# A change to a kernel

A Trainium2 kernel in raw Bass. Each change is traced through the code before it is run; then its result is given, and at the end why.

## The inputs

From the reference program:

~~~python
D_MODEL = 1024
BATCH = 1
SEQ = 2048
DEPTH = 1
DEC_BATCH = 8
DEC_SEQ = 4
PAST_LEN = 16384
PAGE_SIZE = 128
D_MIX = D_MODEL
CONV_CH = D_MIX // 2
CONV_WIDTH = 31
CONV_GROUPS = 4
MLSTM_HEADS = 4
MLSTM_WIDTH = D_MIX - CONV_CH
MLSTM_HEAD_DIM = MLSTM_WIDTH // MLSTM_HEADS
MLSTM_CHUNK = 64
D_FF = ((8 * D_MODEL // 3 + 127) // 128) * 128
FFN_CONV_WIDTH = 3
PLE_DIM = 256
EPS = 1e-6
OFF_Q = 2 * CONV_CH
OFF_K = OFF_Q + MLSTM_WIDTH
OFF_V = OFF_K + MLSTM_WIDTH
OFF_O = OFF_V + MLSTM_WIDTH
OFF_I = OFF_O + MLSTM_WIDTH
OFF_F = OFF_I + MLSTM_HEADS
IN_COLS = OFF_F + MLSTM_HEADS
kernel_name = "hymba_conformer_mlstm_convffn_step"
_drawn_inputs = setup_inputs
def setup_inputs(seed: int = 0) -> dict:
    key = jax.random.key(seed)
    ks = jax.random.split(key, 32)
    nrm = jax.random.normal
    f32 = jnp.float32
    def gain(kk, n):
        return 1.0 + 0.05 * nrm(kk, (DEPTH, n), f32)
    return {
        "x_prompt": nrm(ks[0], (BATCH, SEQ, D_MODEL), f32),
        "x_sample": nrm(ks[1], (DEC_BATCH, DEC_SEQ, D_MODEL), f32),
        "p_prompt": nrm(ks[2], (DEPTH, BATCH, SEQ, PLE_DIM), f32),
        "p_sample": nrm(ks[3], (DEPTH, DEC_BATCH, DEC_SEQ, PLE_DIM), f32),
        "state_conv_mix": 0.5 * nrm(ks[4], (DEPTH, DEC_BATCH, CONV_WIDTH - 1, CONV_CH), f32),
        "state_mlstm_C": 0.3 * nrm(ks[5], (DEPTH, DEC_BATCH, MLSTM_HEADS, MLSTM_HEAD_DIM, MLSTM_HEAD_DIM), f32),
        "state_mlstm_n": 0.5 * jnp.abs(nrm(ks[6], (DEPTH, DEC_BATCH, MLSTM_HEADS, MLSTM_HEAD_DIM), f32)),
        "state_mlstm_m": nrm(ks[7], (DEPTH, DEC_BATCH, MLSTM_HEADS), f32),
        "state_conv_ffn": nrm(ks[8], (DEPTH, DEC_BATCH, FFN_CONV_WIDTH - 1, 2 * D_FF), f32),
        "g_mix_pre": gain(ks[9], D_MODEL),
        "w_in": nrm(ks[10], (DEPTH, D_MODEL, IN_COLS), f32) * D_MODEL ** -0.5,
        "b_igate": 0.1 * nrm(ks[11], (DEPTH, MLSTM_HEADS), f32),
        "b_fgate": 3.0 + 0.5 * nrm(ks[12], (DEPTH, MLSTM_HEADS), f32),
        "w_conv_mix": nrm(ks[13], (DEPTH, CONV_WIDTH, CONV_CH), f32) * CONV_WIDTH ** -0.5,
        "b_conv_mix": 0.02 * nrm(ks[14], (DEPTH, CONV_CH), f32),
        "g_conv_norm": gain(ks[15], CONV_CH),
        "b_conv_norm": 0.02 * nrm(ks[16], (DEPTH, CONV_CH), f32),
        "g_mlstm_norm": gain(ks[17], MLSTM_WIDTH),
        "w_out": nrm(ks[18], (DEPTH, D_MIX, D_MODEL), f32) * D_MIX ** -0.5,
        "g_mix_post": gain(ks[19], D_MODEL),
        "g_ffn_pre": gain(ks[20], D_MODEL),
        "w_up": nrm(ks[21], (DEPTH, D_MODEL, 2 * D_FF), f32) * D_MODEL ** -0.5,
        "w_conv_ffn": nrm(ks[22], (DEPTH, FFN_CONV_WIDTH, 2 * D_FF), f32) * FFN_CONV_WIDTH ** -0.5,
        "b_conv_ffn": 0.02 * nrm(ks[23], (DEPTH, 2 * D_FF), f32),
        "w_down": nrm(ks[24], (DEPTH, D_FF, D_MODEL), f32) * D_FF ** -0.5,
        "g_ffn_post": gain(ks[25], D_MODEL),
        "g_ple": gain(ks[26], D_MODEL),
        "w_ple": nrm(ks[27], (DEPTH, PLE_DIM, D_MODEL), f32) * PLE_DIM ** -0.5,
        "w_ple_gate": nrm(ks[28], (DEPTH, D_MODEL, D_MODEL), f32) * D_MODEL ** -0.5,
    }
def setup_inputs(seed=0):
    import zlib
    import numpy as np
    out = dict(_drawn_inputs(seed))
    spreads = {}
    factors = {'b_conv_mix': 2.679, 'b_conv_norm': 4.698, 'b_conv_ffn': 3.649, 'g_ple': 23.189}
    for name, (base, spread) in spreads.items():
        noise = np.random.default_rng([zlib.crc32(name.encode()), seed]).standard_normal(out[name].shape)
        drawn = base * np.exp(spread * noise) if base else spread * noise
        out[name] = jnp.asarray(drawn.astype(out[name].dtype))
    for name, factor in factors.items():
        out[name] = (out[name] * factor).astype(out[name].dtype)
    return out
~~~

## The kernel

This version passes the check below. Parts that the changes do not touch are left out, as marked.

~~~python
from contextlib import ExitStack
import numpy as np
import concourse.bass as bass
from concourse import mybir
ALU = mybir.AluOpType
ACT = mybir.ActivationFunctionType
F32 = mybir.dt.float32
F32R = mybir.dt.float32r
BF16 = mybir.dt.bfloat16
P = 128
D = 1024
KD = D // P
SEQ, DEC_B, DEC_S = 2048, 8, 4
SAMP = DEC_B * DEC_S
TOK = SEQ + SAMP
NBLK = 5
T = TOK // NBLK
TP = T - SAMP
# ... lines 19 to 24 left out
H = 4
DF = 2816
FT = DF // P
FH = FT // 2
# ... lines 29 to 98 left out
SPLIT_ON_VECTOR = [SPLIT_NTH[u + RING] for first in (AT[False].u_dna, AT[False].u_dnb) for u in range(first, first + FH)
# ... lines 100 to 135 left out
    def __init__(self, sem, per, ring=0, unit=1):
        self.sem, self.per, self.ring, self.unit = sem, per, ring, unit
    def done(self, blk, k):
        return blk * (self.per * self.unit) + (self.ring + k) * self.unit
    def free(self, blk, j):
        return blk * (self.per * self.unit) + (j + 1) * self.unit
def hymba_layer(nc, t):
    ctx = ExitStack()
    with ctx:
# ... lines 145 to 158 left out
        mix_room = sb("mix_room", [P, 2970])
# ... lines 160 to 186 left out
        sq = temp_room[:, 0:4 * T].rearrange("p (r t) -> p r t", r=4)
# ... lines 188 to 197 left out
        sq_sum = mix_room[:, 5 * T:6 * T]
# ... lines 199 to 245 left out
        s_sq = signal("s_sq", 40)
        s_squse = signal("s_squse", 40, ring=4)
        s_total = signal("s_total", 5)
# ... lines 249 to 287 left out
        s_cout = signal("s_cout", 0, unit=16)
# ... lines 289 to 301 left out
        s_step = signal("s_step", STEPS_DVE)
        s_astep = signal("s_astep", STEPS_ACT)
        s_end = signal("s_end", 0, unit=16)
        w_kept = nc.dram_tensor("w_kept", [UNITS, P, 2 * KD * P], F32, kind="Internal").ap()
        n_const, n_late = 2, 6
        assert n_const + n_late == len(t["consts"])
        state_homes = (("up_dec", up_dec[:, :, :, :, :]), ("a_dec", a_dec[:, :, :, 0:CW - 1]))
        block = ctx.enter_context(nc.Block())
        @block.sync
        def _(sp):
            homes = {"vecs": vecs[:, :], "ident": ident[:, :]}
            late_homes = {"sel": sel[:, :, :], "reset": reset[:, :, :], "mask": out_room[:, 0:2 * T],
                          "w_gates": out_room[:, 2 * T:2 * T + KD * P], "b_gates": b_gates, "m_dec0": m_dec0}
            sp.dma_start(x_next_a, t["x"][0, :, 0:4]).then_inc(s_xna.sem, 16)
            sp.dma_start(x_next_b, t["x"][0, :, 4:8]).then_inc(s_xnb.sem, 16)
            for name, home in homes.items():
                sp.dma_start(home, t["consts"][name]).then_inc(s_const.sem, 16)
            def split_done(r):
                u = split_at(r)
                sp.wait_ge(s_w[u % RING].sem, s_w[u % RING].done(0, u // RING + 1))
            def load_raw(r):
                if r >= RAW:
                    split_done(r - RAW)
                sp.dma_start(w_raw[:, r % RAW, :], t["w_units"][source_of(split_at(r), False)]).then_inc(
                    s_raw[r % RAW].sem, 16)
            def keep(r):
                split_done(r)
                u = split_at(r)
                sp.dma_start(w_kept[source_of(u, False)], w[:, u % RING, :, :].bitcast(F32).rearrange("p s e -> p (s e)")).then_inc(
                    s_kept[u % RING].sem, 16)
            def kept(u):
                sp.wait_ge(s_kept[u % RING].sem, 16 * stores_before(u))
            def used(blk, last, u):
                back = UNITS if u < FRONT else 0
                ends, parts, _ = UNIT_ENDS[last and not back]
                if u + back in parts:
                    sp.wait_ge(s_part.sem, s_part.done(blk, parts[u] + 1))
                else:
                    sp.wait_ge(s_proj.sem, s_proj.done(blk, ends[u + back][0] - back + 1))
            def load_split(blk, last, u):
                used(blk, last, u - RING)
                sp.dma_start(w[:, u % RING, :, :].bitcast(F32).rearrange("p s e -> p (s e)"), w_kept[source_of(u, last)]).then_inc(
                    s_w[u % RING].sem, 16)
            for r in range(RAW):
                load_raw(r)
            for name, home in late_homes.items():
                sp.dma_start(home, t["consts"][name]).then_inc(s_late.sem, 16)
            for r in range(RAW, SPLITS):
                load_raw(r)
                keep(r - RAW)
                for u in range(split_at(r - RAW) + 1, split_at(r - RAW + 1)):
                    kept(u)
                    slot, stores = stores_until(source_of(u, False))
                    sp.wait_ge(s_kept[slot].sem, 16 * stores)
                    load_split(0, False, u)
            for r in range(SPLITS - RAW, SPLITS):
                keep(r)
            for u in range(FRONT + UNITS, FRONT + UNITS + RING):
                kept(u)
            with sp.Fori(1, NBLK - 1) as blk:
                for u in range(FRONT, FRONT + UNITS):
                    load_split(blk, False, u)
            for u in range(FRONT, UNITS):
                load_split(NBLK - 1, True, u)
            sp.wait_ge(s_fin.sem, s_fin.done(NBLK - 1, KD))
            ends = [(t["conv_mix_p"], a_ext[:, :, TP:TP + CW - 1]), (t["conv_mix_s"], a_dec[:, :, :, DEC_S:]),
                    (t["c_p"], c_carry[:, :, :]), (t["m_out"], m_row[:, 1:T + 1]),
                    (t["up_p"], up_tail[:, :, :, :]), (t["up_s"], up_dec[:, :, :, :, :])]
            for dst, src in ends:
                sp.dma_start(dst, src).then_inc(s_end.sem, 16)
            sp.wait_ge(s_end.sem, 16 * len(ends))
            sp.wait_ge(s_yout.sem, s_yout.done(NBLK - 1, 1))
            sp.wait_ge(s_cout.sem, 16 * H)
        @block.gpsimd
        def _(pool):
            def low_part(n, r):
                slot = split_at(r) % RING
                pool.wait_ge(s_hi.sem, n + 1)
                nc.gpsimd.tensor_tensor(w[:, slot, 1, :], w_raw[:, r % RAW, :], w[:, slot, 0, :].bitcast(F32),
                                        ALU.subtract).then_inc(s_w[slot].sem, 16)
# ... lines 382 to 387 stand in the diff
            pe.sem_inc(s_squse.sem, s_squse.ring)
            pe.wait_ge(s_setup.sem, SETUP)
            def split_product(dst, w_hi, w_lo, a_hi, a_lo, first, last):
                mm(dst, w_hi, a_hi, start=first, stop=False)
                mm(dst, w_hi, a_lo, start=False, stop=False)
                return mm(dst, w_lo, a_hi, start=False, stop=last)
            def group(blk, last, g, act, ready=None, part=None, then=None):
                    blocks = blocks_of(g, last)
                    if part is None or part[0] == 0:
                        pe.wait_ge(s_evac.sem, s_evac.free(blk, g))
                    seen = None if part is None or part[0] == 0 else blocks[part[0] - 1][0]
                    for n in range(*(part or (0, len(blocks)))):
                        u, b = blocks[n]
                        if u != seen:
                            pe.wait_ge(s_w[u % RING].sem, s_w[u % RING].done(blk, u // RING + 1))
                            seen = u
                        if ready:
                            ready(n)
                        cols = slice(b * P, b * P + P)
                        ins = split_product(proj[g % 2][:, 0:T], w[:, u % RING, 0, cols], w[:, u % RING, 1, cols],
                                            act[:, n, 0, :], act[:, n, 1, :], n == 0, n == len(blocks) - 1)
                        if (g, n) in UNIT_ENDS[last][2]:
                            ins.then_inc(s_part.sem, 1)
                        if n == len(blocks) - 1:
                            ins.then_inc(s_proj.sem, 1)
                        elif not last and g == G_EARLY + EARLY - 1:
                            ins.then_inc(s_hread.sem, 1)
                        if then and n in then:
                            then[n]()
            def norm_total(blk, n, sums=m4):
                pe.wait_ge(s_squse.sem, s_squse.done(blk, 8 * n + 8))
                for c in range(NCH):
                    ins = mm(sums[0:LC, c:c + 1], sq_sum[:, c * LC:(c + 1) * LC], ones[:, 0:1], start=(c == 0),
                             stop=True, skip_group_check=True)
                ins.then_inc(s_total.sem, 1)
            def norm_spread(blk, n, bank=m3):
                    pe.wait_ge(s_rstd.sem, s_rstd.done(blk, n + 1))
                    for c in range(NCH):
                        ins = nc.tensor.transpose(bank[:, c * LC:(c + 1) * LC], rstd[0:LC, c:c + 1].to_broadcast((LC, P)),
                                                  ident[0:LC, 0:LC])
                    ins.then_inc(s_rb.sem, 1)
            def gates(then=None):
                    for k in range(KD):
                        ins = split_product(m0[0:GATES, 0:T], wg[:, 0, k, :], wg[:, 1, k, :], h[:, k, 0, :], h[:, k, 1, :],
                                            k == 0, k == KD - 1)
                        if k == KD - 1:
                            ins.then_inc(s_gates.sem, 1)
                        if then and k in then:
                            then[k]()
            def two_groups(blk, last, g, act, ready):
                for n in range(KD):
                    group(blk, last, g, act, ready, (n, n + 1))
                    group(blk, last, g + 1, act, None, (n, n + 1))
            norm_total(0, 0, sums=m5)
            norm_spread(0, 0, bank=m2)
            for i in range(FRONT):
                group(0, False, i, h, (lambda n: pe.wait_ge(s_h.sem, s_h.done(0, n + 1))) if i == 0 else None)
                if i == EARLY - 1:
                    pe.wait_ge(s_ready.sem, 3)
                    gates()
            def program(blk, last):
                L = LL if last else LC
                def wait_h(m):
                    return lambda n: pe.wait_ge(s_h.sem, s_h.done(blk, 8 * m + n + 1))
                def row_columns():
                    pe.wait_ge(s_row.sem, s_row.done(blk, 1))
                    for c in range(NCH):
                        ins = nc.tensor.transpose(m0[0:L, c * 96:(c + 1) * 96], stack[0:96, c * L:(c + 1) * L],
                                                  ident[0:96, 0:96])
                    if last:
                        ins = nc.tensor.transpose(m0[0:SAMP, 384:480], stack[0:96, TP:T], ident[0:96, 0:96])
                    ins.then_inc(s_rowT.sem, 1)
                def conv_to_tokens(c):
                    pe.wait_ge(s_conv.sem, s_conv.done(blk, c + 1))
                    if c:
                        pe.wait_ge(s_ctok.sem, s_ctok.done(blk, c))
                    for n in range(NCH):
                        ins = nc.tensor.transpose(m5[0:LC, n * P:(n + 1) * P], cv[:, c, n * LC:(n + 1) * LC],
                                                  ident[:, :])
                    ins.then_inc(s_t1.sem, 1)
# ... lines 468 to 559 left out
                n_next, n_mix, n_ffn, n_post, n_ple = (None, 1, 2, 3, 4) if last else (1, 2, 3, 4, 5)
# ... lines 561 to 565 left out
                for i in range(KD):
                    then = None
                    if not last and i == 2:
                        then = {5: lambda: norm_total(blk, n_next, sums=m5)}
                    elif not last and i == 3:
                        then = {2: lambda: norm_spread(blk, n_next, bank=m2)}
# ... lines 572 to 613 left out
            for blk in range(NBLK):
                program(blk, blk == NBLK - 1)
        @block.scalar
        def _(act):
# ... lines 618 to 638 left out
            def square(blk, n, i, src):
                act.wait_ge(s_squse.sem, s_squse.free(blk, 8 * n + i))
                fn(sq[:, i % 4, :], src, ACT.Square).then_inc(s_sq.sem, 1)
            def root(blk, n, sums=m4, total=None):
                act.wait_ge(s_total.sem, s_total.done(blk, total))
# ... lines 644 to 692 left out
            def program(blk, last, split=False):
                L = LL if last else LC
                at = AT[last]
                n_next, n_mix, n_ffn, n_post, n_ple = (None, 1, 2, 3, 4) if last else (1, 2, 3, 4, 5)
# ... lines 697 to 734 left out
                def head_a(i):
                    act.wait_ge(s_a.sem, s_a.done(blk, i + 1))
                    if last:
                        if i:
                            act.wait_ge(s_cout.sem, 16 * i)
# ... lines 740 to 751 left out
                def head_c(i):
# ... lines 753 to 757 left out
                    if i == H - 1 and not last:
                        act.dma_start(x_next_b, t["x"][blk + 1, :, 4:8]).then_inc(s_xnb.sem, 16)
                        act.wait_ge(s_xna.sem, s_xna.done(blk, 2))
                        for k in range(4):
                            square(blk, n_next, k, x_next(k))
                    if last:
# ... lines 764 to 767 left out
                        act.dma_start(t["c_s"][i], c_dec).then_inc(s_cout.sem, 16)
# ... lines 769 to 791 left out
                if not last:
                    act.wait_ge(s_xnb.sem, s_xnb.done(blk, 2))
                    for k in range(4, KD):
                        square(blk, n_next, k, x_next(k))
                for i in range(KD):
# ... lines 797 to 801 left out
                    if not last:
                        if i == 1:
                            root(blk, n_next, m5, 2)
# ... lines 805 to 823 left out
                root(blk, n_mix, total=2 if last else 3)
# ... lines 825 to 832 left out
                root(blk, n_ffn, total=3 if last else 4)
# ... lines 834 to 865 left out
                for half, (up, down) in enumerate(((at.g_upa, at.g_dna), (at.g_upb, at.g_dnb))):
                    first = half * FH
                    for j in range(first, first + FH):
                        up_pair(j, up + 2 * (j - first))
                        if j > first:
                            high_f(j - 1)
                    gelu(first + FH - 1)
# ... lines 873 to 876 left out
                    high_f(first + FH - 1)
# ... lines 878 to 904 left out
                    kind, i = FIN[n]
                    src = projected(blk, at.g_fin + n)
                    if kind == "ple":
                        act.wait_ge(s_xres.sem, s_xres.done(blk, KD + i + 1))
                        fn(ple_t[:, i, :], src, ACT.Copy).then_inc(s_evac.sem, 1)
                    else:
                        if i >= 2:
                            act.wait_ge(s_fin.sem, s_fin.done(blk, i - 1))
                        fn(sig_t[:, i % 2, :], src, ACT.Sigmoid).then_inc(s_evac.sem, 1)
                    split_next(blk, split, at.g_fin + n)
                root(blk, n_post, total=4 if last else 5)
                front(EARLY)
                act.wait_ge(s_p.sem, s_p.done(blk, 1))
                fn(f[:, KD:KD + PLE, 0, :], p_raw, ACT.Copy).then_inc(s_phi.sem, 1)
                if last:
                    for i in range(KD):
                        ple_squares([i])
                        finish(i)
                    root(blk, n_ple, total=5)
                    ple_high(range(KD))
                else:
                    ple_squares([0])
                    front(EARLY + 1)
                    ple_squares(range(1, 4))
                    front(EARLY + 2)
                    ple_squares(range(4, 7))
                    front(EARLY + 3)
                    ple_squares([7])
                    root(blk, n_ple, total=6)
                    for i in range(KD):
                        finish(i)
                        ple_high([i])
                    gate_rows(blk, 1)
                for n in range(KD, len(FIN)):
                    finish(n)
                for half in range(2):
                    act.wait_ge(s_fin.sem, s_fin.done(blk, 4 * half + 4))
                    act.dma_start(t["y"][blk, :, 4 * half:4 * half + 4],
                                  x[:, 4 * half:4 * half + 4, :]).then_inc(s_yout.sem, 16)
            program(0, False, split=True)
            for blk in range(1, NBLK - 1):
                program(blk, False)
            program(NBLK - 1, True)
        @block.vector
        def _(dve):
            v = nc.vector
            dve.sem_inc(s_gluuse.sem, s_gluuse.ring)
            dve.sem_inc(s_fconv.sem, s_fconv.ring)
            for dst, value in ((a_ext[:, :, T:], 0.0), (m_row[:, :], 0.0), (c_carry[:, :, :], 0.0),
                               (up_tail[:, :, :, :], 0.0), (stack[:, :], 0.0), (ones[:, :], 1.0), (eps, EPS),
                               (ln_mv, 0.0), (small[0:H, 72:84], 0.0)):
                v.memset(dst, value).then_inc(s_setup.sem, 1)
            dve.wait_ge(s_const.sem, 16 * n_const)
            dve.wait_ge(s_setup.sem, SETUP)
            def late_setup():
                dve.wait_ge(s_late.sem, 16 * n_late)
                v.tensor_copy(ident_b[:, :], ident[:, :]).then_inc(s_ready.sem, 1)
                v.tensor_copy(mask_b[:, :, :], out_room[:, 0:2 * T].rearrange("p (n t) -> p n t", n=2)).then_inc(s_ready.sem, 1)
                dve.wait_ge(s_gate_hi.sem, 1)
                v.tensor_tensor(wg[:, 1, :, :], w_gates[:, :, 0:GATES], wg[:, 0, :, :].bitcast(F32),
                                ALU.subtract).then_inc(s_ready.sem, 1)
            def program(blk, last, next_last=False, first=False, opening=False):
                L = LL if last else LC
                step = [0]
                at = AT[last]
                n_next, n_mix, n_ffn, n_post, n_ple = (None, 1, 2, 3, 4) if last else (1, 2, 3, 4, 5)
                hf_next, hf_ffn, hf_ple = (None, 1, 2) if last else (1, 2, 3)
                m_next, m_ffn, m_again, m_ple = (None, 1, None, 2) if last else (1, 2, 3, 4)
                before = 0 if first else STEPS_FIRST + (0 if opening else STEPS_OPENING) + (step3[0] - STEPS_DVE if last else 0)
                def mark(ins):
                    ins.then_inc(s_step.sem, 1)
                    step[0] += 1
                    return step[0]
                def after(n):
                    dve.wait_ge(s_step.sem, s_step.done(blk, before + n))
                def link(ins):
                    after(mark(ins))
                def col(name, i):
                    return vecs[:, VEC[name] + i:VEC[name] + i + 1]
                def inverse_root(n):
# ... lines 985 to 990 stand in the diff
                        dve.wait_ge(s_sq.sem, s_sq.done(blk, 8 * n + i + 1))
                        if i > 1:
                            dve.wait_ge(s_squse.sem, s_squse.done(blk, 8 * n + i))
                        v.tensor_tensor(sq_sum, sq[:, 0, :] if i == 1 else sq_sum, sq[:, i % 4, :],
                                        ALU.add).then_inc(s_squse.sem, 2 if i == 1 else 1)
                def low_h(m, i, dst, src):
                    dve.wait_ge(s_hhi.sem, s_hhi.done(blk, 8 * m + i + 1))
                    v.tensor_tensor(dst[:, i, 1, :], src, dst[:, i, 0, :].bitcast(F32),
                                    ALU.subtract).then_inc(s_h.sem, 1)
                def scaled(m, gain, i):
                    if i >= 4:
                        dve.wait_ge(s_h.sem, s_h.done(blk, 8 * m + i - 3))
                    v.scalar_tensor_tensor(hf[:, i % 4, :], x[:, i, :], col(gain, i), m3[:, 0:T], ALU.mult,
                                           ALU.mult).then_inc(s_hf.sem, 1)
                def normalise_first(n, m, gain, count):
                    dve.wait_ge(s_rb.sem, s_rb.done(blk, n + 1))
                    for i in range(count):
                        scaled(m, gain, i)
                def normalise_rest(m, gain, dst, count):
                    for i in range(KD):
                        low_h(m, i, dst, hf[:, i % 4, :])
                        if i + count < KD:
                            scaled(m, gain, i + count)
                def normalise_next(m, tiles):
                    for i in tiles:
                        v.scalar_tensor_tensor(x_next(i), x_next(i), col("g_mix_pre", i), m2[:, 0:T], ALU.mult,
                                               ALU.mult).then_inc(s_hf.sem, 1)
                    low_next(m, tiles)
                def low_next(m, tiles):
                    for i in tiles:
                        low_h(m, i, h, x_next(i))
                def add_residual(n, gain, n_after):
                    dve.wait_ge(s_rb.sem, s_rb.done(blk, n + 1))
                    marks = []
                    for i in range(KD + 1):
                        if i < KD:
                            marks.append(mark(v.scalar_tensor_tensor(out[:, i, :], out[:, i, :], col(gain, i),
                                                                     m3[:, 0:T], ALU.mult, ALU.mult)))
                        if i:
                            after(marks[i - 1])
                            v.tensor_tensor(x[:, i - 1, :], x[:, i - 1, :], out[:, i - 1, :],
                                            ALU.add).then_inc(s_xres.sem, 1)
                        if i >= 3:
                            sum_squares(n_after, [i - 3])
                    sum_squares(n_after, range(KD - 2, KD))
                def glu(c, lst, nth):
                    if c == 0:
                        n = mark(v.tensor_copy(a_ext[:, :, 0:CW - 1], a_ext[:, :, T:T + CW - 1]))
                        after(n)
                    dve.wait_ge(s_evac.sem, s_evac.done(blk, nth * G_EARLY + 2 * c + 2))
                    a, s = glu_v[:, c % 2, :], glu_s[:, c % 2, :]
                    if lst:
                        v.tensor_tensor(a_dec[:, c, :, CW - 1:], a[:, TP:T].rearrange("p (b r) -> p b r", r=DEC_S),
                                        s[:, TP:T].rearrange("p (b r) -> p b r", r=DEC_S), ALU.mult)
                        v.tensor_tensor(a_ext[:, c, CW - 1:CW - 1 + TP], a[:, 0:TP], s[:, 0:TP],
                                        ALU.mult).then_inc(s_gluuse.sem, 1)
                    else:
                        v.tensor_tensor(a_ext[:, c, CW - 1:], a, s, ALU.mult).then_inc(s_gluuse.sem, 1)
                def conv(pair, lst, nth, marks, taps):
                    n = TP if lst else T
                    for k in taps:
                        for c in (2 * pair, 2 * pair + 1):
                            acc, wt = cv[:, c, :], col("w_conv_mix", c * CW + k)
                            if k == 0:
                                dve.wait_ge(s_gluuse.sem, s_gluuse.done(blk, 4 * nth + c + 1))
                            else:
                                after(marks[-1 if k == CW - 1 and c % 2 else -2])
                            if lst:
                                dec = acc[:, TP:T].rearrange("p (b r) -> p b r", r=DEC_S)
                                if k == 0:
                                    v.tensor_scalar(dec, a_dec[:, c, :, k:k + DEC_S], wt, col("b_conv_mix", c),
                                                    ALU.mult, ALU.add)
                                else:
                                    v.scalar_tensor_tensor(dec, a_dec[:, c, :, k:k + DEC_S], wt, dec, ALU.mult, ALU.add)
                            if k == 0:
                                ins = v.tensor_scalar(acc[:, 0:n], a_ext[:, c, k:k + n], wt, col("b_conv_mix", c),
                                                      ALU.mult, ALU.add)
                            else:
                                ins = v.scalar_tensor_tensor(acc[:, 0:n], a_ext[:, c, k:k + n], wt, acc[:, 0:n],
                                                             ALU.mult, ALU.add)
# ... lines 1071 to 1074 left out
                def make_rows(lst, nth):
# ... lines 1076 to 1079 left out
                    if lst:
                        first = slice(TP, T, DEC_S)
                        n2 = mark(v.tensor_copy(row_t, row_f))
                        n3 = mark(v.tensor_copy(row_u, row_i))
                        n4 = mark(v.tensor_tensor(t_dec, row_f[:, first], m_dec0, ALU.add))
                        after(n4)
                        v.tensor_tensor(row_u[:, first], t_dec, row_i[:, first], ALU.max)
                        link(v.memset(row_t[:, first], -1e30))
# ... lines 1088 to 1090 left out
                    link(v.tensor_tensor_scan(m_row[:, 1:T + 1], scan_f, scan_i, m_row[:, 0:1], ALU.add, ALU.max))
                    link(v.tensor_tensor_scan(row_b, reset[:, int(lst), :], row_f, 0.0, ALU.mult, ALU.add))
# ... lines 1093 to 1096 left out
                    if lst:
                        v.tensor_tensor(stack[32:32 + H, TP:T].rearrange("p (b r) -> p b r", r=DEC_S),
                                        row_u[:, TP:T].rearrange("p (b r) -> p b r", r=DEC_S),
                                        m_dec0.unsqueeze(2).to_broadcast((H, DEC_B, DEC_S)), ALU.add)
                    v.tensor_tensor(stack[32:32 + H, 0:NCH * L].rearrange("p (c l) -> p c l", l=L),
                                    row_u[:, 0:NCH * L].rearrange("p (c l) -> p c l", l=L),
                                    m_row[:, 0:(NCH - 1) * L + 1:L].unsqueeze(2).to_broadcast((H, NCH, L)),
                                    ALU.add).then_inc(s_row.sem, 1)
                if first:
                    sum_squares(0, range(KD))
# ... lines 1107 to 1187 left out
                def head_b(i):
# ... lines 1189 to 1191 left out
                    for c in range(NCH):
                        kv = m2[:, c * E1:(c + 1) * E1] if c < 3 else m3[:, 0:E1]
                        dst = c_st[:, c + 1, :] if c < 3 else c_carry[:, i, :]
                        ins = v.scalar_tensor_tensor(dst, c_st[:, c, :], decay[:, c:c + 1], kv, ALU.mult, ALU.add)
# ... lines 1196 to 1207 left out
                def head_c(i):
                    dve.wait_ge(s_inter.sem, s_inter.done(blk, i + 1))
                    v.tensor_tensor(h_tok[0:L, i, 0:3, :], m0[0:L, 0:3 * E1].rearrange("p (c e) -> p c e", e=E1),
                                    inter[0:L, 0:3, :], ALU.add)
                    v.tensor_tensor(h_tok[0:L, i, 3, :], m1[0:L, 0:E1], inter[0:L, 3, :], ALU.add).then_inc(s_cuse.sem, 1)
                    dve.wait_ge(s_cuse.sem, s_cuse.done(blk, i + 1))
                    divide(i, 0, NCH, L)
                    if last:
                        dve.wait_ge(s_decint.sem, i + 1)
                        link(v.tensor_tensor(h_tok[0:SAMP, i, 4, :], m1[0:SAMP, 0:E1], inter[0:SAMP, 4, :], ALU.add))
# ... lines 1218 to 1220 left out
                        for src, b0, nb in ((m0, 0, 3), (m2, 3, 3), (m3, 6, 2)):
                            ins = v.tensor_tensor(c_dec[:, b0:b0 + nb, :], c_dec[:, b0:b0 + nb, :],
                                                  src[:, 0:nb * E1].rearrange("p (b e) -> p b e", e=E1), ALU.add)
# ... lines 1224 to 1226 left out
                if opening:
                    conv(1, False, 0, marks, range(CW // 2, 3 * CW // 4))
                head_b(0)
                if opening:
# ... lines 1231 to 1261 left out
                if last:
                    dve.wait_ge(s_cout.sem, 16 * H)
                if last:
                    sum_squares(n_mix, range(KD))
                else:
                    sum_squares(n_next, range(KD))
                    inverse_root(n_next)
                    dve.wait_ge(s_rb.sem, s_rb.done(blk, n_next + 1))
                    normalise_next(m_next, range(4))
                    sum_squares(n_mix, range(3))
                    normalise_next(m_next, range(4, KD))
                    sum_squares(n_mix, range(3, KD))
# ... lines 1274 to 1287 left out
                def conv_ffn(j):
# ... lines 1289 to 1292 left out
                    for k in range(3):
                        for n in range(2):
                            wt = col("w_conv_ffn", (2 - k) * 2 * FT + n * FT + j)
                            src, dst = s[:, n, 2 - k:2 - k + wide], acc[:, n, 0:wide]
                            if k == 0:
                                ins = v.tensor_scalar(dst, src, wt, col("b_conv_ffn", n * FT + j), ALU.mult, ALU.add)
                            else:
                                after(marks[n])
                                ins = v.scalar_tensor_tensor(dst, src, wt, dst, ALU.mult, ALU.add)
# ... lines 1302 to 1326 left out
                def low_part(u):
                    if not opening or SPLIT_NTH.get(u) not in SPLIT_ON_VECTOR:
# ... lines 1329 to 1341 left out
                for half, first in enumerate((0, FH)):
                    for j in range(first, first + FH):
                        if j > first:
# ... lines 1345 to 1347 left out
                        conv_next(half, range(j - first + 10 * half, j - first + 10 * half + 1))
                    gated(first + FH - 1)
                    low_f(first + FH - 1)
# ... lines 1351 to 1358 left out
                for i in range(KD):
                    dve.wait_ge(s_evac.sem, s_evac.done(blk, at.g_dnb + i + 1))
                    low_parts(at.g_dnb + i)
                    v.tensor_tensor(out[:, i, :], out[:, i, :], hf[:, i % 4, :], ALU.add).then_inc(s_dnadd.sem, 1)
# ... lines 1363 to 1366 left out
                    if i >= 4:
                        sum_squares(n_post, range(4) if i == 4 else [i - 1])
                sum_squares(n_post, [KD - 1])
# ... lines 1370 to 1384 left out
                for n, (kind, i) in enumerate(FIN):
# ... lines 1386 to 1389 left out
                    v.tensor_tensor(x[:, i, :], x[:, i, :], sig_t[:, i % 2, :], ALU.add).then_inc(s_fin.sem, 1)
                if next_last:
                    step3[0] = step[0]
                steps = STEPS_DVE + (STEPS_OPENING if opening else 0)
                assert last or next_last or step[0] == steps, f"{steps} steps are {step[0]}"
            step3 = [0]
            program(0, False, first=True)
            program(0, False, opening=True)
            for blk in range(1, NBLK - 2):
                program(blk, False)
            program(NBLK - 2, False, next_last=True)
            program(NBLK - 1, True)
# ... lines 1402 to 1406 left out
def kernel(**inputs):
# ... lines 1408 to 1410 left out
    def tokens(prompt, sample):
        rows = np.concatenate([prompt.reshape(SEQ, -1), sample.reshape(SAMP, -1)], axis=0)
        return rows.reshape(NBLK, T, -1, P).transpose(0, 3, 2, 1)
# ... lines 1414 to 1475 left out
    outs = {
        "y": (NBLK, P, KD, T), "conv_mix_p": (P, CT, CW - 1), "conv_mix_s": (P, CT, DEC_B, CW - 1),
# ... lines 1478 to 1507 left out
~~~

## The check

Each version is built for the chip and then run in the instruction-level simulator with its race detector on. The run must end, and the outputs must be finite and agree with the reference within bounds. A version can fail by a data race, a semaphore race, a deadlock, NaN or inf, wrong values, a read of memory that it has not written, or a refusal by the build. The simulator fills memory that was never written with NaN and refuses most reads of bytes that still belong to an earlier tile.

## Change 1, to the kernel above

~~~diff
--- before.py
+++ after.py
@@ -382,6 +382,18 @@
             for r in range(SPLITS):
                 if r not in SPLIT_ON_VECTOR:
                     low_part(r, r)
+            def sum_squares(blk, n, total):
+                pool.wait_ge(s_total.sem, s_total.done(blk, total - 1))
+                for i in range(1, KD):
+                    pool.wait_ge(s_sq.sem, s_sq.done(blk, 8 * n + i + 1))
+                    if i > 1:
+                        pool.wait_ge(s_squse.sem, s_squse.done(blk, 8 * n + i))
+                    nc.gpsimd.tensor_tensor(sq_sum, sq[:, 0, :] if i == 1 else sq_sum, sq[:, i % 4, :],
+                                            ALU.add).then_inc(s_squse.sem, 2 if i == 1 else 1)
+            for blk in range(1, NBLK):
+                last = blk == NBLK - 1
+                for n in range(1, 5) if last else range(2, 6):
+                    sum_squares(blk, n, n + 1)
         @block.tensor
         def _(pe):
             mm = nc.tensor.matmul
@@ -985,6 +997,8 @@
                     dve.wait_ge(s_std.sem, s_std.done(blk, n + 1))
                     v.reciprocal(rstd[0:LC, :], std[0:LC, :]).then_inc(s_rstd.sem, 1)
                 def sum_squares(n, tiles):
+                    if not (first or opening) and n != n_next:
+                        return
                     for i in tiles:
                         if i == 0:
                             continue
~~~

### Trace

1. Hunks in order.
   - Hunk 1 (`@block.gpsimd`): after the `low_part` loop, adds `sum_squares(blk, n, total)` and a loop over blocks 1 to 4. It reads `sq` (`temp_room[:, 0:4 * T]`), writes `sq_sum` (`mix_room[:, 5 * T:6 * T]`), waits on `s_total`, `s_sq` and `s_squse`, and increments `s_squse`.
   - Hunk 2 (`@block.vector`): `sum_squares` returns at once when `not (first or opening) and n != n_next`. Its waits on `s_sq` and `s_squse`, its adds and its increments leave the Vector queue in blocks 1 to 4, except for `n_next`.

2. Coverage of norms. Blocks 1 to 3 have `n_next, ... = (1, 2, 3, 4, 5)`. Vector keeps n=1, and Pool's `range(2, 6)` takes 2, 3, 4, 5. Block 4 has `(None, 1, 2, 3, 4)`. Vector drops every norm, because `n != None` always holds, and Pool's `range(1, 5)` takes 1 to 4. Block 0 runs with `first=True` and then `opening=True`, so all of it stays on Vector. No norm is summed twice and none is skipped.

3. `s_total` values. `done(blk, k)` is 5·blk + k. Block 0 makes six totals (n=0 to 5). In block 1, n=1 raises the count to 7, which matches `root(blk, n_next, m5, 2)` waiting for 5+2. Pool at block 1, n=2, `total`=3, waits for `done(1, 2)` = 7. That is exactly the n=1 total, so the tensor engine has read the Vector-made `sq_sum`. A middle trip, block 2, n=4: waits `done(2, 4)` = 14, the n=3 total (11 before the block, then 12, 13, 14). Block 4, n=1: waits `done(4, 1)` = 21 = 1 + 4·5, the previous block's n=5 total. Last trip, block 4, n=4: waits 24. The write of `sq_sum` after the tensor engine's read of the previous sum is therefore ordered.

4. `s_sq` and `s_squse` values. For block 1, n=2, i=1, Pool waits `s_sq` ≥ 40+16+2 = 58, so squares 0 and 1 have both landed. It increments `s_squse` by 2, giving 40+4+18 = 62. At i=2 it waits `done(1, 18)` = 62, its own previous add. At i=7 it ends on 68 = 40+4+24. `norm_total` waits `done(blk, 8 * n + 8)` = 68. The seven adds give 2+6 = 8 increments per norm, as before. The Trainium skill warns that consecutive Pool instructions are no barrier between its cores; the `s_squse` wait at each i closes the accumulation on `sq_sum`.

5. Can increments from two engines mix on `s_squse`? Vector's n=1 and Pool's n=2 are separated by the `s_total` wait, since that total follows all eight Vector increments. In the other direction, Vector's n=1 in block 2 must follow Pool's n=5 of block 1. Vector applies `add_residual(n_post, ...)` and later FIN work that depends on the last norm's spread, but the exact `inverse_root(n_ple)` call is in left-out lines. `inverse_root` itself waits `s_std.done(blk, n + 1)`, and the root behind that follows the total. The printed shape gives no ambiguous increment.

6. Legality. `sq` and `sq_sum` are SBUF views of F32 and nothing is in PSUM, so Pool may add them. `sq[:, 0, :]` and `sq_sum` both have width T = 2080/5 = 416. No new memory is taken, and `sum_squares` contains no `mark`, so the step assertion is unaffected.

7. Deadlock. Pool reaches the new loop after its split `low_part` calls, whose inputs are weights and `s_hi`. ACT's squares wait `s_squse.free`, fed four slots ahead by the ring. Block 1's n=2 needs the n=1 total, and that sum stays on Vector ahead of `inverse_root(n_next)`. Vector no longer blocks inside `add_residual`, which only lets `s_xres` run sooner. No cycle appears.

8. The removed calls stood in Vector program order, so any wait that Vector makes just before a sum also protected that sum. Which such waits exist? In the last block the code reads
   `if last: dve.wait_ge(s_cout.sem, 16 * H)`
   followed directly by `if last: sum_squares(n_mix, range(KD))`. The wait remains on Vector, but the sum now runs on Pool, which has no `s_cout` wait anywhere in the diff.

9. What does `s_cout` guard? ACT's head_c does `act.dma_start(t["c_s"][i], c_dec).then_inc(s_cout.sem, 16)`. This DMA reads `c_dec` out, once per head, four times. ACT's `head_a` waits `16 * i` only for i = 1, 2, 3, which covers the DMAs of heads 0 to 2. The fourth DMA is covered by Vector's 64 and by SP's wait at the very end. The first Vector write after that wait in the printed code was `sq_sum`, in `mix_room`. The home of `c_dec` is in left-out lines. The wait's position immediately before the sum points to `c_dec` and `sq_sum` sharing bytes of `mix_room`.

10. Could the wait instead guard `sq`? Those slots are written by ACT's `square`, and the first four squares need only `s_squse.free` slots from the previous norm. A Vector wait would not hold them back, so it does not explain that use. A later Vector write could also be the object, but the sum is the nearest one.

11. Is Pool held after the fourth DMA by another path? Pool at block 4, n=1 waits `s_total` ≥ 21, satisfied at the end of block 3, and `s_sq` ≥ 160+8+2 = 170. The squares follow ACT's evacuation of the output projection. That projection depends on the heads' mixed outputs, which the printed lines tie to `h_tok` and not to the arrival of `c_s[3]`. ACT issues the DMA before those squares, but issue is not completion: the Trainium skill says the full semaphore increment is what shows that a DMA has finished. Nothing printed on ACT, the tensor engine or Pool waits for 64 on `s_cout` before the squares. Pool's i=1 add can therefore write `sq_sum` while the DMA still reads `c_dec`.

12. Other shared space, briefly. In blocks 1 to 3 the n=1 sum is still written by Vector, so earlier Vector uses of those bytes precede Pool's n=2 through `s_total`. For `n_post`, ACT's squares follow `s_dnadd`, which Vector raises after its feed-forward work. In the last block Vector's updates of `c_dec` are waited on before the DMA is issued only in left-out lines. These do not alter the finding.

13. Weighing. Counts, coverage and legality hold. The uncovered place is the first Pool sum of block 4, which lost the `s_cout` ≥ 64 guard. If `c_dec` shares bytes with `sq_sum`, as the placement of the guard suggests, a DMA read and a Pool write have no order on any schedule, and the race detector should report that first. The reservation is the unprinted layout. The forecast is a data race in the last block.

Verdict before the run: it fails with a data race (chance of passing: 24 in 100).

### Result

The version failed with a data race.

~~~text
RaceCondition: Single-core race (core 0)
WRITE(mix_room) without proper synchronization with prior op WRITE(mix_room) which is Pool instruction #109, but this WRITE is only synchronized with Pool instructions through #108.
Prior Instruction I-1412 :  PL TensorTensor out=[dt.float32@mix_room_set+2080:[[2970, 128], [1, 416]]] in=[dt.float32@temp_room_set:[[3328, 128], [1, 416]], dt.float32@temp_room_set+416:[[3328, 128], [1, 416]]] op=AluOpType.add  update:S[s_squse]+=2
Current Instruction I-23983 : DVE TensorTensor out=[dt.float32@mix_room_set+2080:[[2970, 128], [1, 416]]] in=[dt.float32@temp_room_set:[[3328, 128], [1, 416]], dt.float32@temp_room_set+416:[[3328, 128], [1, 416]]] op=AluOpType.add  update:S[s_squse]+=2
~~~

## Trying a fix

The message names two adds with the same inputs, `sq` slots 0 and 1, and output column 2080 = 5·T, `sq_sum`. Pool's #109 and Vector's I-23983 are both an `i == 1` add, each raising `s_squse` by 2. Change 1's guard reads `first` when `sum_squares` is called, but `for half, first in enumerate((0, FH)):` rebinds that name in the enclosing `program`. Afterwards `first` is FH = 11, so in blocks 1 to 4 Vector still sums `n_post`, and likely `n_ple`, beside Pool. Nothing orders the two copies. A repair needs a test that the loop cannot change: `blk` is zero exactly for both block-0 calls. Separately, Pool's first sum in the last block lost Vector's preceding `s_cout` wait; `c_dec` likely shares its bytes, so Pool needs that wait too.

~~~diff
--- before.py
+++ after.py
@@ -385,4 +385,6 @@
             def sum_squares(blk, n, total):
                 pool.wait_ge(s_total.sem, s_total.done(blk, total - 1))
+                if blk == NBLK - 1 and n == 1:
+                    pool.wait_ge(s_cout.sem, 16 * H)
                 for i in range(1, KD):
                     pool.wait_ge(s_sq.sem, s_sq.done(blk, 8 * n + i + 1))
@@ -998,5 +1000,5 @@
                     v.reciprocal(rstd[0:LC, :], std[0:LC, :]).then_inc(s_rstd.sem, 1)
                 def sum_squares(n, tiles):
-                    if not (first or opening) and n != n_next:
+                    if blk and n != n_next:
                         return
                     for i in tiles:
~~~

With `blk` as the test, each norm has one summing engine and eight `s_squse` increments, so the planned counts hold. The added wait for 64 cannot close a cycle: ACT issues the four DMAs in its heads, before the squares that Pool sums. The risk is a second fault behind the first: left-out users of `mix_room` or `temp_room` may have relied on the removed Vector waits. The printed chain through `s_total` and `s_std` covers the sums, so passing is more likely. Chance of passing: 73 in 100.

The patched version passed the check.

The run confirms that the two hunks together pass; no run tested either alone, and the patched version was not run on a chip. The `blk` test cures the fault and keeps the sums on Pool. The `s_cout` wait rests on a guess at left-out lines, that `c_dec` shares bytes with `sq_sum`; its need is not proven. If they share none, it only gives up an overlap of the last DMA with Pool's first sum.

## Why change 1 failed

The rule comes from the code: a nested Python function reads a name of its enclosing function as it stands at the call, so a loop target there changes what a later call sees. In the kernel before the change Vector alone made these sums, in its program order, so no flag decided who wrote `sq_sum`.

A chip would be harmed too: nothing orders the two engines, squares can be added twice, and the doubled increments let `norm_total` start early.

The trace in hindsight. The forecast was right, but by a wrong cause: the trace blamed `s_cout`.

- Step 1, "except for `n_next`", is false: `n_post` and `n_ple` stay on Vector.
- Step 2, "Vector drops every norm" and "No norm is summed twice", is false: 4 and 5 in blocks 1 to 3, and 3 and 4 in block 4, have two writers.
- Step 4, "8 increments per norm", holds for n = 2; the norms with two writers get 16. There "closes the accumulation on `sq_sum`" is false too, because Vector's increments can satisfy Pool's `s_squse` wait.
- Step 5, "no ambiguous increment", is false for those norms. Its "that total follows all eight Vector increments" is false in blocks 2 and 3: block 1 leaves `s_squse` 16 too high, at 108, and `norm_total` for n = 1 of block 2 waits only for 100. For the same reason, step 12's ground fails in blocks 2 and 3: only in block 1 does Vector's n=1 sum precede Pool's n=2 "through `s_total`".
- Step 7, "Vector no longer blocks inside `add_residual`", is false for the call whose `n_after` is `n_ple`: there `sum_squares` still waits and adds.
- Step 13, "Counts, coverage and legality hold", is false for counts and coverage; legality holds. "The race detector should report that first" is false too: the report pairs a Pool write with a Vector write, not with a DMA. Its "in the last block" is false as the place where the fault begins: norms 4 and 5 already have two writers in block 1.

Steps 9 to 11 rest on the unprinted home of `c_dec`. No run confirms that second fault. The patched version would not have it: Pool waits for `16 * H` before its first sum of block 4.

To carry over. When a change makes a nested helper test a name of its outer function, search that function for later rebindings of the name, loop targets included, and evaluate the test at each call. When sums move to another engine, check that the old engine really skips each one.
